# A change to a kernel

A Trainium2 kernel in raw Bass. Each change is traced through the code before it is run; then its result is given, and at the end why.

## The inputs

From the reference program:

~~~python
D_MODEL = 1024
BATCH = 1
SEQ = 256
DEPTH = 1
N_MIXERS = 2
ATT_HEADS = 8
ATT_HEAD_DIM = D_MODEL // ATT_HEADS
MOBA_BLOCK = 256
MOBA_TOPK = 3
MOBA_QUERY_CHUNK = 32
MLSTM_HEADS = 8
MLSTM_DV = D_MODEL // MLSTM_HEADS
MLSTM_DQK = MLSTM_DV // 2
MLSTM_CHUNK = 64
GATE_SOFTCAP = 15.0
D_FF = 4 * D_MODEL
RMS_EPS = 1e-6
N_ATTN_LAYERS = (DEPTH + N_MIXERS - 1) // N_MIXERS
N_MLSTM_LAYERS = DEPTH // N_MIXERS
DEPTH_2 = 2
N_A_LAYERS = DEPTH_2 // 2
N_B_LAYERS = DEPTH_2 - N_A_LAYERS
HGRN_EXPAND = 128
HGRN_HEADS = D_MODEL // HGRN_EXPAND
HGRN_DK = HGRN_EXPAND
HGRN_DV = D_MODEL // HGRN_HEADS
HGRN_D_KEY = HGRN_HEADS * HGRN_DK
HGRN_D_VAL = HGRN_HEADS * HGRN_DV
HGRN_CHUNK = 64
NSA_HEADS = 16
NSA_KV_HEADS = 4
NSA_GROUP = NSA_HEADS // NSA_KV_HEADS
NSA_HEAD_DIM = D_MODEL // NSA_HEADS
NSA_Q_WIDTH = NSA_HEADS * NSA_HEAD_DIM
N_BRANCH = 3
CMP_BLOCK = 32
CMP_STRIDE = 16
CMP_HIDDEN = 256
SEL_BLOCK = 64
N_SELECT = 16
WINDOW = 512
Q_BLOCK = 128
ROPE_THETA = 10000.0
def setup_inputs(seed=0):
    out = dict(first_inputs(seed))
    for name, value in second_inputs(seed + 1).items():
        if name != "x":
            out[name + "_2"] = value
    return out
def setup_inputs(seed=0):
    import zlib
    import numpy as np
    out = dict(_drawn_inputs(seed))
    spreads = {}
    factors = {'ada_b_2': 3.36,
     'norm_mix_2': 8.0,
     'norm_ffn_2': 8.0,
     'hgrn_out_norm_2': 8.0,
     'kv_ada_b_2': 8.0,
     'kv_norm_2': 28.311,
     'nsa_k_norm_2': 28.271,
     'cmp_pos_2': 34.426,
     'nsa_q_norm_2': 28.24}
    for name, (base, spread) in spreads.items():
        noise = np.random.default_rng([zlib.crc32(name.encode()), seed]).standard_normal(out[name].shape)
        drawn = base * np.exp(spread * noise) if base else spread * noise
        out[name] = __import__('jax').numpy.asarray(drawn.astype(out[name].dtype))
    for name, factor in factors.items():
        out[name] = (out[name] * factor).astype(out[name].dtype)
    return out
~~~

## The kernel

This version passes the check below. Parts that the changes do not touch are left out, as marked.

~~~python
from contextlib import ExitStack
import numpy as np
import concourse.bass as bass
from concourse import mybir
F32 = mybir.dt.float32
F32R = mybir.dt.float32r
BF16 = mybir.dt.bfloat16
ALU = mybir.AluOpType
ACT = mybir.ActivationFunctionType
AX = mybir.AxisListType.X
P = 128
T = 256
TT = T // P
D = 1024
KD = D // P
# ... lines 16 to 21 left out
NH, NKV, NG, DN = 16, 4, 4, 64
# ... lines 23 to 25 left out
CHID = 256
# ... lines 27 to 29 left out
Q_QKV = 0
Q_WO = Q_QKV + N_QKV
# ... lines 32 to 36 left out
Q_KVA = Q_NQ + 1
Q_KVB = Q_KVA + 1
Q_CMP = Q_KVB + 1
Q_NOUT = Q_CMP + 1
# ... lines 41 to 49 left out
A_QKV = 0
A_WO = A_QKV + N_QKV
# ... lines 52 to 58 left out
VR = {"mix_pre": 0, "ffn_pre": 8, "mix2": 16, "ffn2": 32, "kvn": 48, "c": 56, "pos": 64}
def constants():
    t = np.arange(P)
    ident = np.eye(P, dtype=np.float32)
# ... lines 63 to 90 left out
    bm = (t[:, None] // 16 == np.arange(8)[None, :]).astype(np.float32)
# ... lines 92 to 104 left out
def build(nc, a, out):
    with ExitStack() as ctx:
        def sb(name, shape, dt=F32):
            return ctx.enter_context(nc.sbuf_tensor(name, shape, dt))
        def sem(name):
            return ctx.enter_context(nc.semaphore(name))
        raw = sb("raw", [P, 4, 2048])
        whi = sb("whi", [P, 4, 2048], F32R)
        wlo = sb("wlo", [P, 4, 2048], F32R)
        adaw = sb("adaw", [P, 2, 2048])
        adaacc = sb("adaacc", [P, 512])
        xhi = sb("xhi", [P, KD, T], F32R)
        xlo = sb("xlo", [P, KD, T], F32R)
        hhi = sb("hhi", [P, 4, T], F32R)
        hlo = sb("hlo", [P, 4, T], F32R)
        res = sb("res", [P, TT, D])
        gain_b = sb("gain_b", [P, D])
        small = sb("small", [P, SMALL_W])
        vcol = sb("vcol", [P, 96])
        bcol = sb("bcol", [P, 4 * M_END])
        adacol = sb("adacol", [P, 4 * M_END])
        gs = sb("gs", [P, KD])
# ... lines 127 to 131 left out
        rstd = stat[:, 2:4]
# ... lines 133 to 135 left out
        identb = sb("identb", [P, P], BF16)
        causb = sb("causb", [P, 384], BF16)
        AR = 16592
        arena = sb("arena", [P, AR])
        psum = ctx.enter_context(nc.psum_tensor("psum", [P, 8, 512], F32))
        def cst(name):
            lo, hi_ = SMALL[name]
            return small[:, lo:hi_]
        ident = cst("ident")
        def area(lo, *shape):
            n = int(np.prod(shape))
            v = arena[:, lo:lo + n]
            if len(shape) == 1:
                return v
            names = "abcde"[:len(shape)]
            return v.rearrange(f"p ({' '.join(names)}) -> p {' '.join(names)}", **{k: s for k, s in zip(names, shape)})
# ... lines 152 to 154 left out
        vrow1 = area(11600, P)
        vrow2 = area(11728, P)
# ... lines 157 to 159 left out
        qkv = area(0, TT, 3 * D)
# ... lines 161 to 165 left out
        relu = area(0, TT, 512)
# ... lines 167 to 209 left out
        ksq = area(14800, 1024)
# ... lines 211 to 216 stand in the diff
        gat3 = area(14400, TT, 48)
        w2s = area(14544, 2, 2, DN)
        hidt = area(14800, CHID)
        hid = area(15056, 2, 124)
# ... lines 221 to 232 left out
        raw_full = [sem(f"raw_full{s}") for s in range(4)]
        hi_ready = [sem(f"hi_ready{s}") for s in range(4)]
        lo_ready = [sem(f"lo_ready{s}") for s in range(4)]
        used = [sem(f"used{s}") for s in range(4)]
        ada_full = [sem(f"ada_full{s}") for s in range(2)]
# ... lines 238 to 243 stand in the diff
        aff_ready = sem("aff_ready")
        p_sq, p_rstd, p_res = [sem("p_" + s) for s in ("sq", "rstd", "res")]
        evac_a, evac_d = sem("evac_a"), sem("evac_d")
        acc_done = sem("acc_done")
        act_done, gate_done, h_turned, h_sq, h_hi, h_lo = [sem(s) for s in ("act_done", "gate_done", "h_turned", "h_sq", "h_hi", "h_lo")]
        bg_turned, bg_saved = sem("bg_turned"), sem("bg_saved")
        a_qk, a_qks, a_s, a_m, a_e, a_pt, a_pts, a_o, a_os = [sem("a_" + s) for s in ("qk", "qks", "s", "m", "e", "pt", "pts", "o", "os")]
        t_turned, t_hi, t_x = sem("t_turned"), sem("t_hi"), sem("t_x")
# ... lines 252 to 260 left out
        k_ = {n: sem("k_" + n) for n in ("even", "evens", "wgh", "wgl", "flat", "hid", "hidst", "hidT", "hids", "kc", "kcs", "sq", "rs", "kcd", "kct", "kcts",
                                         "vb", "vbs", "krope", "kT", "kTs", "g", "gts", "gT", "gs", "gm", "qsq", "ksq", "qT", "qTs", "qr0", "qr1", "qrT", "qrTs",
                                         "cs", "cm", "ce", "cp", "cT", "cTs", "co", "cos", "tables", "clear", "free", "mask")}
        w_s, w_m, w_e, w_pt, w_pts, w_o, w_os, w_sum, v_one = [sem("w_" + s) for s in ("s", "m", "e", "pt", "pts", "o", "os", "sum", "one")]
# ... lines 265 to 270 left out
        UNITS = 2 * NH // 2
# ... lines 272 to 292 left out
        def _(sp):
# ... lines 294 to 321 left out
            def ada(w, half, m, nb):
# ... lines 323 to 326 left out
                sp.dma_start(dst, v[:, :, bass.ds(nb * 512, 512)]).then_inc(ada_full[half], 16)
# ... lines 328 to 330 left out
# ... lines 331 to 346 stand in the diff
            sp.dma_start(dist, a["k_dist"]).then_inc(dist_in, 16)
# ... lines 348 to 455 left out
        def _(pool):
# ... lines 457 to 465 left out
            def norm(j, i):
                pool.wait_ge(n_sq, 2 * j + i + 1)
                rsqrt(ss[:, i:i + 1], rstd[:, i:i + 1], stat[:, 40 + i:41 + i], mhalf[:, 0:1], 1.0 / D, n_rstd)
            def norms(j):
                for i in range(TT):
                    norm(j, i)
            def post(k, i):
                pool.wait_ge(p_sq, 2 * k + i + 1)
                rsqrt(stat[:, 36 + i:37 + i], stat[:, 38 + i:39 + i], stat[:, 42 + i:43 + i], mhalf[:, 0:1], 1.0 / D, p_rstd)
# ... lines 475 to 480 left out
            gp.dma_start(onb[:], a["hgrn_out_norm_2"][0].partition_broadcast(P)).then_inc(onb_in, 16)
# ... lines 482 to 488 stand in the diff
            post(1, 1)
            norms(2)
            pool.wait_ge(p_res, 4)
            gp.dma_start(lev, a["k_levels"]).then_inc(lev_in, 16)
            pool.wait_ge(n_x, 12)
# ... lines 494 to 533 left out
            gp.tensor_tensor(kcg, knb[:, 0, :], knb[:, 3, :], ALU.mult).then_inc(k_["clear"], 1)
# ... lines 535 to 576 left out
        def _(act):
# ... lines 578 to 580 left out
            def split(s, n, width=2048):
                act.wait_ge(raw_full[s], 32 * n + (32 - 32 * unsent[s]))
                if not isinstance(n, int) or n > 0:
                    act.wait_ge(used[s], n)
                sc.copy(whi[:, s, 0:width], raw[:, s, 0:width]).then_inc(hi_ready[s], 1)
# ... lines 586 to 588 left out
            def norm_high(k, i):
                for g in range(2):
                    act.wait_ge(n_affine, 4 * k + 2 * i + g + 1)
                    c = slice(i * P, (i + 1) * P)
                    sc.copy(xhi[:, 4 * g:4 * g + 4, c], xf[:, 4 * g:4 * g + 4, c]).then_inc(n_hi, 1)
            def post(k, i):
                if i == 0:
                    act.wait_ge(acc_done, k + 1)
                else:
                    act.wait_ge(used[3], ACC_END[k] + 1)
                sc.activation(junk[:, i, :], psum[:, 2 * i:2 * i + 2, :].rearrange("p b n -> p (b n)"), ACT.Square,
                              accum_out=stat[:, 36 + i:37 + i]).then_inc(p_sq, 1)
            def turn_high(k, b):
                act.wait_ge(t_turned, 4 * k + b + 1)
                sc.copy(xhi[:, 2 * b:2 * b + 2, :], psum[:, 4 + b, :].rearrange("p (k t) -> p k t", k=2)).then_inc(t_hi, 1)
            def turn(k):
                for b in range(4):
                    turn_high(k, b)
# ... lines 607 to 623 stand in the diff
            sc.copy(distb, dist[:, 0:384])
# ... lines 625 to 630 left out
# ... lines 631 to 637 stand in the diff
# ... lines 638 to 641 left out
                    sc.copy(qkT[:, h % 2, T:2 * T], psum[:, h % 2, T:2 * T]).then_inc(a_qks, 1)
# ... lines 643 to 651 left out
            turn(0)
# ... lines 653 to 668 stand in the diff
# ... lines 669 to 844 left out
            act.wait_ge(evac_d, G_KV + 2)
            act.wait_ge(k_["clear"], 1)
# ... lines 847 to 849 left out
# ... lines 850 to 866 stand in the diff
                act.wait_ge(w_m, u + 1)
                if u >= 2:
                    act.wait_ge(w_pt, u - 1)
                for j in range(2):
# ... lines 871 to 903 stand in the diff
# ... lines 904 to 907 left out
        def _(v):
            ve = nc.vector
            chain = Chain(v, dve)
            def split(s, n, width=2048):
                v.wait_ge(hi_ready[s], n + 1)
                ve.tensor_tensor(wlo[:, s, 0:width], raw[:, s, 0:width], whi[:, s, 0:width].bitcast(F32),
                                 ALU.subtract).then_inc(lo_ready[s], 1)
# ... lines 915 to 933 left out
            def mods(key, gain, upto, n=24):
# ... lines 935 to 937 left out
                ve.tensor_tensor(adacol[:, c:c + n], adacol[:, c:c + n], bcol[:, c:c + n], ALU.add).then_inc(aff_ready, 1)
                v.wait_ge(aff_ready, ("order", 0, 1, "kv", 2, 3).index(key))
                affine_cols(c, gain)
            def affine_cols(c, gain):
                chain(ve.tensor_copy(sh[:], adacol[:, c:c + 8]))
# ... lines 943 to 948 stand in the diff
                affine(k, j, i, 1, shift)
                low(k, i, 0)
                low(k, i, 1)
            def affine(k, j, i, g, shift=True):
                v.wait_ge(n_turned, 4 * j + 2 * i + g + 1)
                for q in range(4):
                    kt = 4 * g + q
                    src = psum[:, 4 + 2 * i + g, q * P:(q + 1) * P]
                    dst = xf[:, kt, i * P:(i + 1) * P]
                    if shift:
                        ins = ve.tensor_scalar(dst, src, gs[:, kt:kt + 1], sh[:, kt:kt + 1], ALU.mult, ALU.add)
                    else:
                        ins = ve.tensor_scalar(dst, src, gs[:, kt:kt + 1], None, ALU.mult)
                ins.then_inc(n_affine, 1)
            def low(k, i, g):
                v.wait_ge(n_hi, 4 * k + 2 * i + g + 1)
                c = slice(i * P, (i + 1) * P)
                ve.tensor_tensor(xlo[:, 4 * g:4 * g + 4, c], xf[:, 4 * g:4 * g + 4, c],
                                 xhi[:, 4 * g:4 * g + 4, c].bitcast(F32), ALU.subtract).then_inc(n_x, 1)
            def turn_low(k, b):
                v.wait_ge(t_hi, 4 * k + b + 1)
                ve.tensor_tensor(xlo[:, 2 * b:2 * b + 2, :], psum[:, 4 + b, :].rearrange("p (k t) -> p k t", k=2),
                                 xhi[:, 2 * b:2 * b + 2, :].bitcast(F32), ALU.subtract).then_inc(t_x, 1)
            def turn(k):
                for b in range(4):
                    turn_low(k, b)
            def evac(n, p, dst):
                v.wait_ge(used[2 * p + 1], n + 1)
                ve.tensor_copy(dst, psum[:, 2 * p + 1, 0:dst.shape[-1]]).then_inc(evac_d, 1)
# ... lines 978 to 990 left out
            def residual(k, i):
                gained(k, i)
                if k < 2:
                    v.wait_ge(p_rstd, 2 * k + i + 1)
                    ve.scalar_tensor_tensor(res[:, i, :], y[:, i, :], stat[:, 38 + i:39 + i], res[:, i, :],
                                            ALU.mult, ALU.add).then_inc(p_res, 1)
                else:
                    ve.tensor_tensor(res[:, i, :], res[:, i, :], y[:, i, :], ALU.add).then_inc(p_res, 1)
# ... lines 999 to 1011 stand in the diff
                for p in range(2):
# ... lines 1013 to 1019 stand in the diff
# ... lines 1020 to 1055 left out
            split(0, Q_FF1)
# ... lines 1057 to 1066 stand in the diff
                if prior is not None:
# ... lines 1068 to 1295 left out
            v.wait_ge(k_["flat"], 1)
            ve.tensor_tensor(nkd.rearrange("p i b h r d -> p (i b h) r d"), kr.rearrange("p x h d -> p (x h) d").unsqueeze(2).to_broadcast([P, 16, 2, DN]),
                             nst[:, 32:48].unsqueeze(2).unsqueeze(3).to_broadcast([P, 16, 2, DN]), ALU.mult).then_inc(k_["krope"], 1)
# ... lines 1299 to 1309 stand in the diff
                v.wait_ge(w_s, u + 1)
                if u >= 2:
# ... lines 1312 to 1317 stand in the diff
                o = psum[:, 6, 0:260].rearrange("p (i j d) -> p i j d", i=2, j=2)
# ... lines 1319 to 1328 left out
            def compressed(w):
                if w == 3:
                    v.wait_ge(k_["kc"], 1)
                    ve.tensor_copy(kcv[0:60, :, :], psum[0:60, 7, 256:384].rearrange("p (j d) -> p j d", j=2)).then_inc(k_["kcs"], 1)
# ... lines 1333 to 1389 stand in the diff
            up_starts(6, 5, 3)
# ... lines 1391 to 1397 left out
        def _(pe):
            te = nc.tensor
            def mm(dst, lhsT, rhs, start=True, stop=True, open_=False):
                return te.matmul(dst, lhsT, rhs, start=start, stop=stop, skip_group_check=open_)
            def three(dst, lhi, llo, s, c0, n, start, stop, open_=False):
                wh, wl = whi[:, s, c0:c0 + n], wlo[:, s, c0:c0 + n]
                mm(dst, lhi, wh, start, False, open_)
# ... lines 1405 to 1416 stand in the diff
                        kt = 2 * b + q
                        ins = te.transpose(psum[:, 4 + b, q * T + i * P:q * T + (i + 1) * P], x[:, i, kt * P:(kt + 1) * P], ident)
                ins.then_inc(t_turned, 1)
            def turn(k, x):
                for b in range(4):
                    turn_part(b, x)
            def item_ready(s, n):
                pe.wait_ge(lo_ready[s], n + 1)
# ... lines 1425 to 1438 left out
            def project_part(n, p, half, i, width=512):
                s = 2 * p + half
                for k in range(4):
                    kt = 4 * half + k
                    ins = three(psum[:, 2 * p + i, 0:width], xhi[:, kt, i * P:(i + 1) * P], xlo[:, kt, i * P:(i + 1) * P],
                                s, k * width, width, kt == 0, kt == KD - 1)
                if i == TT - 1:
# ... lines 1446 to 1452 stand in the diff
                        pe.wait_ge(n_x, 4 * fresh + 2 * i + half + 1)
# ... lines 1454 to 1456 left out
                for half in range(2):
# ... lines 1458 to 1468 stand in the diff
                                        s, k * D + f * 512, 512, kt == 0, kt == KD - 1)
                    if i == 1:
# ... lines 1471 to 1478 stand in the diff
                if late is not None:
# ... lines 1480 to 1504 left out
            def open_acc():
# ... lines 1506 to 1519 stand in the diff
# ... lines 1520 to 1522 left out
            pe.wait_ge(evac_a, G_HIN)
            pe.wait_ge(evac_d, G_HIN)
            for h in range(H1 + 3):
# ... lines 1526 to 1550 left out
                if 3 <= h:
# ... lines 1552 to 1558 left out
                    mm(o[:, P:T], pT1[:, g % 2, P:T], vv[:, 0, :], True, False)
# ... lines 1560 to 1566 stand in the diff
                    ins = three(psum[:, bank + i, :], xhi[:, kt, i * P:(i + 1) * P], xlo[:, kt, i * P:(i + 1) * P],
                                s, k * 512, 512, kt == 0, kt == KD - 1)
# ... lines 1569 to 1575 stand in the diff
                for i in range(TT):
                    for s in range(2):
                        item_ready(s, n)
                        pe.wait_ge(n_x, 4 * fresh + 2 * i + s + 1)
# ... lines 1580 to 1838 left out
            turned(lambda x, i: nkd[:, i, x // NKV, x % NKV, :, :].rearrange("p r d -> p (r d)"), "kT")
# ... lines 1840 to 1859 stand in the diff
                    pe.wait_ge(w_pts, u - 2)
# ... lines 1861 to 1867 stand in the diff
                       causb[:, 0:P].unsqueeze(1).to_broadcast([P, 2, P]), True, False, True)
                for c0, q0, n, k0 in ((0, 0, P, 0), (P, P, P, 0), (T, P, P, P)):
                    for j in range(2):
                        r = 64 * j
# ... lines 1872 to 1877 stand in the diff
                for j in range(2):
# ... lines 1879 to 1881 left out
            def values(u):
                g, b, hq, bank = unit(u)
                pe.wait_ge(w_pts, u + 1)
                wait(pe, w_os, u)
                for j in range(2):
                    x = pT2[u % 2][:, j, :]
                    for c, i, k, start, stop in ((0, 0, 0, True, True), (1, 1, 0, True, False), (2, 1, 1, False, True)):
                        for z in (0, 64):
                            o = psum[z:z + 64, 6, 130 * i + 65 * j:130 * i + 65 * j + 65]
                            ins = mm(o, x[:, c * P + z:c * P + z + 64], vaug[:, k, b, g, :], start, stop)
# ... lines 1892 to 1897 stand in the diff
# ... lines 1898 to 1904 left out
                elif w == 4:
                    pe.wait_ge(k_["kcs"], 1)
                    selv = cst("selv").rearrange("p (h m) -> p h m", h=2)
# ... lines 1908 to 1918 stand in the diff
                       maskb.unsqueeze(2).to_broadcast([P, TT, NH, 16]), True, False, True)
                    for i in range(TT):
                        for a2 in range(NH // 2):
                            for z in (0, 64):
# ... lines 1923 to 1929 stand in the diff
# ... lines 1930 to 1932 left out
                elif w in (UNITS - 1, UNITS):
# ... lines 1934 to 1939 stand in the diff
                            r = slice(64 * x, 64 * x + 64)
# ... lines 1941 to 1959 stand in the diff
# ... lines 1960 to 1974 left out
~~~

## The check

Each version is built for the chip and then run in the instruction-level simulator with its race detector on. The run must end, and the outputs must be finite and agree with the reference within bounds. A version can fail by a data race, a semaphore race, a deadlock, NaN or inf, wrong values, a read of memory that it has not written, or a refusal by the build. The simulator fills memory that was never written with NaN and refuses most reads of bytes that still belong to an earlier tile.

## Change 1, to the kernel above

~~~diff
--- before.py
+++ after.py
@@ -211,6 +211,7 @@
         nkd = area(10240, TT, 2, NKV, 2, DN)
         ob2 = area(0, TT, NH, DN)
         vbd = area(10240, 2, 8, DN)
+        vb = area(2048, 2, DN)
         fl = area(12288, 2, CB // 2, NCMP, NKV)
         pb2 = [area(12288 + 768 * j, 2, 384) for j in range(2)]
         nst = area(14208, 192)
@@ -238,6 +239,7 @@
         ada_used = [sem(f"ada_used{s}") for s in range(2)]
         ada_step, ada_turned, ada_saved = sem("ada_step"), sem("ada_turned"), sem("ada_saved")
         consts_in, x_in, vec_in = sem("consts_in"), [sem(f"x_in{i}") for i in range(TT)], sem("vec_in")
+        mix_in, mix_turned, gs_ready = sem("mix_in"), sem("mix_turned"), sem("gs_ready")
         vec_turned, vec_saved, c_ready, ones_set = sem("vec_turned"), sem("vec_saved"), sem("c_ready"), sem("ones_set")
         gain_in = sem("gain_in")
         n_sq, n_rstd, n_y, n_turned, n_affine, n_hi, n_x = [sem("n_" + s) for s in ("sq", "rstd", "y", "turned", "affine", "hi", "x")]
@@ -331,16 +333,8 @@
             sp.dma_start(small[:], a["k_small"]).then_inc(consts_in, 16)
             for i in range(TT):
                 sp.dma_start(res[:, i, :], a["x"][0].rearrange("(i p) d -> p i d", p=P)[:, i, :]).then_inc(x_in[i], 16)
-            for name, src in (("mix_pre", a["norm_mix_pre"]), ("ffn_pre", a["norm_ffn_pre"]), ("mix2", a["norm_mix_2"]),
-                              ("ffn2", a["norm_ffn_2"]), ("c", a["c_2"])):
-                r = src.rearrange("l (k p) -> (l k) p", p=P)
-                sp.dma_start(vrow1[VR[name]:VR[name] + r.shape[0], :], r).then_inc(vec_in, 16)
-            sp.dma_start(vrow1[VR["kvn"]:VR["kvn"] + 8, :], a["kv_norm_2"].rearrange("(k p) -> k p", p=P)).then_inc(vec_in, 16)
-            sp.dma_start(vrow1[VR["pos"]:VR["pos"] + 32, :],
-                         a["cmp_pos_2"].rearrange("j (a r) d -> (j a) (r d)", r=2)).then_inc(vec_in, 16)
-            sp.dma_start(vrow2[0:72, :], a["ada_b_2"][0:3].rearrange("l (k p) -> (l k) p", p=P)).then_inc(vec_in, 16)
-            sp.dma_start(vrow2[72:88, :], a["kv_ada_b_2"].rearrange("(k p) -> k p", p=P)).then_inc(vec_in, 16)
-            sp.dma_start(vrow2[88:112, :], a["ada_b_2"][3:4].rearrange("l (k p) -> (l k) p", p=P)).then_inc(vec_in, 16)
+            r = a["norm_mix_pre"].rearrange("l (k p) -> (l k) p", p=P)
+            sp.dma_start(vrow1[0:8, :], r).then_inc(mix_in, 16)
             w = a["attn_w_qkv"][0]
             for s in range(4):
                 wide(w, s, 0, s // 2)
@@ -482,7 +476,7 @@
             gp.dma_start(gain_b[:], a["norm_mix_post"][0].partition_broadcast(P)).then_inc(gain_in, 16)
             for i in range(TT):
                 post(0, i)
-                norm(1, i)
+            norms(1)
             pool.wait_ge(p_res, 2)
             gp.dma_start(gain_b[:], a["norm_ffn_post"][0].partition_broadcast(P)).then_inc(gain_in, 16)
             post(1, 0)
@@ -607,17 +601,27 @@
             def evac(n, p, dst):
                 act.wait_ge(used[2 * p + 1], n + 1)
                 sc.copy(dst, psum[:, 2 * p, 0:dst.shape[-1]]).then_inc(evac_a, 1)
+            for name, src in (("ffn_pre", a["norm_ffn_pre"]), ("mix2", a["norm_mix_2"]), ("ffn2", a["norm_ffn_2"]), ("c", a["c_2"])):
+                r = src.rearrange("l (k p) -> (l k) p", p=P)
+                sc.dma_start(vrow1[VR[name]:VR[name] + r.shape[0], :], r).then_inc(vec_in, 16)
+            sc.dma_start(vrow1[VR["kvn"]:VR["kvn"] + 8, :], a["kv_norm_2"].rearrange("(k p) -> k p", p=P)).then_inc(vec_in, 16)
+            sc.dma_start(vrow1[VR["pos"]:VR["pos"] + 32, :],
+                         a["cmp_pos_2"].rearrange("j (a r) d -> (j a) (r d)", r=2)).then_inc(vec_in, 16)
+            sc.dma_start(vrow2[0:72, :], a["ada_b_2"][0:3].rearrange("l (k p) -> (l k) p", p=P)).then_inc(vec_in, 16)
+            sc.dma_start(vrow2[72:88, :], a["kv_ada_b_2"].rearrange("(k p) -> k p", p=P)).then_inc(vec_in, 16)
+            sc.dma_start(vrow2[88:112, :], a["ada_b_2"][3:4].rearrange("l (k p) -> (l k) p", p=P)).then_inc(vec_in, 16)
+            split(0, Q_QKV)
+            norm_high(0, 0)
+            split(1, Q_QKV)
+            norm_high(0, 1)
+            act.wait_ge(vec_turned, 1)
+            sc.copy(vcol[:], psum[:, 2, 0:96]).then_inc(vec_saved, 1)
+            sc.copy(bcol[:], psum[:, 2, 128:128 + 112]).then_inc(vec_saved, 1)
+            for s in (2, 3):
+                split(s, Q_QKV)
             for i in range(TT):
                 act.wait_ge(x_in[i], 16)
                 sc.activation(y[:, i, :], res[:, i, :], ACT.Square, accum_out=ss[:, i:i + 1]).then_inc(n_sq, 1)
-            act.wait_ge(vec_turned, 1)
-            sc.copy(vcol[:], psum[:, 0, 0:96]).then_inc(vec_saved, 1)
-            sc.copy(bcol[:], psum[:, 0, 128:128 + 112]).then_inc(vec_saved, 1)
-            split(0, Q_QKV)
-            norm_high(0, 0)
-            norm_high(0, 1)
-            for s in (1, 2, 3):
-                split(s, Q_QKV)
             act.wait_ge(vec_saved, 1)
             sc.activation(cact[:], vcol[:, VR["c"]:VR["c"] + 8], ACT.Silu).then_inc(c_ready, 1)
             act.wait_ge(dist_in, 16)
@@ -631,7 +635,9 @@
             with act.Fori(0, N_QKV) as t:
                 for p in range(2):
                     split(2 * p, t + 1)
-                    evac(t + Q_QKV, p, qkv[:, 0, bass.ds(t * 1024 + p * 512, 512)])
+                    act.wait_ge(used[2 * p + 1], t + (Q_QKV + 1))
+                    act.wait_ge(n_rstd, 1)
+                    sc.mul(qkv[:, 0, bass.ds(t * 1024 + p * 512, 512)], psum[:, 2 * p, :], rstd[:, 0:1]).then_inc(evac_a, 1)
                     split(2 * p + 1, t + 1)
             for h in range(H1 + 1):
                 if h < H1:
@@ -653,16 +659,17 @@
             split(0, Q_FF1)
             split(1, Q_FF1)
             post(0, 0)
+            norm_high(1, 0)
+            post(0, 1)
             norm_square(1, 0)
-            post(0, 1)
+            norm_high(1, 1)
             norm_square(1, 1)
-            norm_high(1, 0)
-            norm_high(1, 1)
             def mlp1(t, first=False, last=False):
                 split(0, t + (Q_FF1 + 1))
                 act.wait_ge(used[1], t + (Q_FF1 + 1))
                 for i in range(TT):
-                    sc.activation(relu[:, i, :], psum[:, (0 if first else 4) + i, :], ACT.Relu).then_inc(act_done, 1)
+                    act.wait_ge(n_rstd, 2 + i + 1)
+                    sc.activation(relu[:, i, :], psum[:, (0 if first else 4) + i, :], ACT.Relu, scale=rstd[:, i:i + 1]).then_inc(act_done, 1)
                 split(1, t + (Q_FF1 + 1))
                 split(2, t + Q_FF1)
                 for b in range(2):
@@ -850,17 +857,6 @@
             act.wait_ge(used[1], Q_KVB + 1)
             sc.copy(vaug[:, 0, :, :, 0:DN].rearrange("p b h d -> p (b h) d"), psum[:, 0, :].rearrange("p (x d) -> p x d", d=DN)).then_inc(evac_a, 1)
             turned_save("kT", nkT.rearrange("p b h t -> p (b h) t"))
-            act.wait_ge(k_["hid"], 1)
-            act.wait_ge(k_["clear"], 2)
-            for j in range(2):
-                r = slice(64 * j, 64 * j + 60)
-                ins = sc.activation(hidt[r, :], psum[r, 2, 0:CHID], ACT.Silu)
-            ins.then_inc(k_["hidst"], 1)
-            for s in (2, 3):
-                act.nop().then_inc(hi_ready[s], 1)
-                unsent[s] = 1
-            for s in range(4):
-                act.nop().then_inc(hi_ready[s], 1)
             def weights(u):
                 g, b, hq, bank = unit(u)
                 m = nst[:, 8 * (u % 2):8 * (u % 2) + 4].rearrange("p (j i) -> p j i", j=2)
@@ -871,33 +867,53 @@
                     sc.activation(pb2[u % 2][:, j, 0:P], psum[:, bank + j, 0:P], ACT.Exp, bias=m[:, j, 0:1])
                     ins = sc.activation(pb2[u % 2][:, j, P:384], psum[:, bank + j, P:384], ACT.Exp, bias=m[:, j, 1:2])
                 ins.then_inc(w_e, 1)
+            weights(0)
+            weights(1)
+            act.wait_ge(k_["hid"], 1)
+            act.wait_ge(k_["clear"], 2)
+            for j in range(2):
+                r = slice(64 * j, 64 * j + 60)
+                ins = sc.activation(hidt[r, :], psum[r, 4, 0:CHID], ACT.Silu)
+            ins.then_inc(k_["hidst"], 1)
+            for s in (2, 3):
+                act.nop().then_inc(hi_ready[s], 1)
+                unsent[s] = 1
+            for s in range(4):
+                act.nop().then_inc(hi_ready[s], 1)
             def weights_save(u):
                 g, b, hq, bank = unit(u)
                 act.wait_ge(w_pt, u + 1)
                 if u >= 2:
                     act.wait_ge(w_o, u - 1)
                 sc.copy(pT2[u % 2], psum[:, bank:bank + 2, 0:384]).then_inc(w_pts, 1)
-            weights(0)
             for w in range(1, UNITS + 1):
-                if w < UNITS:
+                if 1 < w < UNITS:
                     weights(w)
                 weights_save(w - 1)
                 if w == 1:
                     act.wait_ge(k_["hidT"], 1)
                     sc.copy(hid, psum[:, 7, 0:256].rearrange("p (h c) -> p h c", h=2)[:, :, 0:124]).then_inc(k_["hids"], 1)
-                elif w == 4:
-                    split(0, Q_NOUT)
-                elif w == 10:
+                elif w in (2, 3, 4, 5):
+                    if w == 2:
+                        act.wait_ge(raw_full[0], 32 * Q_NOUT + 32 - 32 * unsent[0])
+                        act.wait_ge(used[0], Q_NOUT)
+                    c = slice(512 * (w - 2), 512 * (w - 1))
+                    ins = sc.copy(whi[:, 0, c], raw[:, 0, c])
+                    if w == 5:
+                        ins.then_inc(hi_ready[0], 1)
+                elif w == 9:
                     act.wait_ge(k_["cm"], 1)
                     sc.activation(pc, pc, ACT.Exp).then_inc(k_["ce"], 1)
-                elif w == 11:
-                    split(1, Q_NOUT)
-                elif w == 13:
+                elif w == 14:
                     act.wait_ge(k_["cT"], 1)
                     sc.copy(pcT.rearrange("p j t -> p (j t)"), psum[:, 7, :]).then_inc(k_["cTs"], 1)
+            turn_high(2, 0)
+            turn_high(2, 1)
+            split(1, Q_NOUT)
+            turn_high(2, 2)
+            turn_high(2, 3)
             split(2, Q_NOUT)
             split(3, Q_NOUT)
-            turn(2)
             split(0, Q_F2B)
             up_starts(Q_F2B, 6, 5)
             mlp2(0, Q_F2B, HT_F2B, first=True)
@@ -943,6 +959,7 @@
                 chain(ve.scalar_tensor_tensor(gs[:], adacol[:, c + 8:c + 16], 1.0, vcol[:, gain:gain + 8], ALU.add, ALU.mult))
             def norm_scale(j, i):
                 v.wait_ge(n_rstd, 2 * j + i + 1)
+                v.wait_ge(n_sq, 2 * j + i + 1)
                 ve.tensor_scalar(y[:, i, :], res[:, i, :], rstd[:, i:i + 1], None, ALU.mult).then_inc(n_y, 1)
             def normed_tile(k, j, i, shift=True):
                 affine(k, j, i, 0, shift)
@@ -999,13 +1016,17 @@
             def gate_save(k, bank=4):
                 v.wait_ge(bg_turned, k + 1)
                 ve.tensor_copy(gain_b[:, :], psum[:, bank:bank + 2, :].rearrange("p b n -> p (b n)")).then_inc(bg_saved, 1)
-            v.wait_ge(vec_saved, 1)
-            chain(ve.tensor_copy(gs[:], vcol[:, 0:8]))
-            norm_scale(0, 0)
-            norm_scale(0, 1)
-            normed_tile(0, 0, 0, False)
+            v.wait_ge(mix_turned, 1)
+            chain(ve.tensor_copy(gs[:], psum[:, 0, 0:8]))
+            v.nop().then_inc(gs_ready, 1)
+            affine(0, 0, 0, 0, False)
+            affine(0, 0, 0, 1, False)
+            split(0, Q_QKV)
+            low(0, 0, 0)
+            low(0, 0, 1)
+            split(1, Q_QKV)
             normed_tile(0, 0, 1, False)
-            for s in range(4):
+            for s in (2, 3):
                 split(s, Q_QKV)
             v.wait_ge(c_ready, 1)
             def qkv_step(t):
@@ -1013,7 +1034,10 @@
                     split(2 * p, t + 1)
                     if p == 0:
                         ada(t, 0)
-                    evac(t + Q_QKV, p, qkv[:, 1, bass.ds(t * 1024 + p * 512, 512)])
+                    v.wait_ge(used[2 * p + 1], t + (Q_QKV + 1))
+                    v.wait_ge(n_rstd, 2)
+                    ve.tensor_scalar(qkv[:, 1, bass.ds(t * 1024 + p * 512, 512)], psum[:, 2 * p + 1, :], rstd[:, 1:2], None,
+                                     ALU.mult).then_inc(evac_d, 1)
                     split(2 * p + 1, t + 1)
                     if p == 0:
                         ada(t, 1)
@@ -1057,10 +1081,8 @@
             ada_save(A_WO)
             split(1, Q_FF1)
             residual(0, 0)
-            norm_scale(1, 0)
+            normed_tile(1, 1, 0, False)
             residual(0, 1)
-            normed_tile(1, 1, 0, False)
-            norm_scale(1, 1)
             normed_tile(1, 1, 1, False)
             def mlp1(t, m=None, prior=None, more=None):
                 split(0, t + (Q_FF1 + 1))
@@ -1299,11 +1321,6 @@
             v.wait_ge(used[1], Q_KVB + 1)
             ve.tensor_copy(vaug[:, 1, :, :, 0:DN].rearrange("p b h d -> p (b h) d"), psum[:, 1, :].rearrange("p (x d) -> p x d", d=DN)).then_inc(evac_d, 1)
             gate_save(2, 0)
-            v.wait_ge(k_["hid"], 1)
-            for s in (2, 3):
-                v.nop().then_inc(lo_ready[s], 1)
-            for s in range(4):
-                v.nop().then_inc(lo_ready[s], 1)
             def maxima(u):
                 g, b, hq, bank = unit(u)
                 m = nst[:, 8 * (u % 2):8 * (u % 2) + 4].rearrange("p (j i) -> p j i", j=2)
@@ -1312,6 +1329,13 @@
                     v.wait_ge(w_e, u - 1)
                 ve.tensor_reduce(m[:, :, 0], psum[:, bank:bank + 2, 0:P], AX, ALU.max, negate=True)
                 ve.tensor_reduce(m[:, :, 1], psum[:, bank:bank + 2, P:384], AX, ALU.max, negate=True).then_inc(w_m, 1)
+            maxima(0)
+            maxima(1)
+            v.wait_ge(k_["hid"], 1)
+            for s in (2, 3):
+                v.nop().then_inc(lo_ready[s], 1)
+            for s in range(4):
+                v.nop().then_inc(lo_ready[s], 1)
             def scaled(u):
                 g, b, hq, bank = unit(u)
                 r = nst[:, 4 + 8 * (u % 2):8 + 8 * (u % 2)].rearrange("p (i j) -> p i j", j=2)
@@ -1333,57 +1357,65 @@
                     v.wait_ge(k_["kcs"], 1)
                     chain(ve.tensor_tensor(kcd[0:60, 0, :], kcv[0:60, 0, :], kcv[0:60, 0, :], ALU.mult))
                     ve.tensor_reduce(nst[0:60, 160:161], kcd[0:60, 0, :], AX, ALU.add).then_inc(k_["sq"], 1)
-                elif w == 5:
-                    v.wait_ge(k_["vb"], 1)
-                    for j in range(2):
-                        ins = ve.tensor_tensor(vbd[:, j, :, :], psum[:, 7, DN * j:DN * j + DN].unsqueeze(1).to_broadcast([P, 8, DN]),
-                                               cst("bm").unsqueeze(2).to_broadcast([P, 8, DN]), ALU.mult)
-                    ins.then_inc(k_["vbs"], 1)
+                elif w == 4:
                     v.wait_ge(k_["rs"], 3)
                     for j in range(2):
                         ins = ve.scalar_tensor_tensor(kcd[0:60, j, :], kcv[0:60, 0, :], nst[0:60, 161:162], kcg[0:60, :], ALU.mult, ALU.mult)
                     ins.then_inc(k_["kcd"], 1)
-                elif w == 7:
+                elif w == 5:
+                    v.wait_ge(k_["vb"], 1)
+                    chain(ve.tensor_copy(vb, psum[:, 7, 0:2 * DN].rearrange("p (j d) -> p j d", j=2)))
                     v.wait_ge(k_["kct"], 1)
                     for r in range(2):
                         ins = ve.tensor_copy(kcB[64 * r:64 * r + 64, :, r, 0:NCMP],
                                              psum[64 * r:64 * r + 64, 7, 128:188].rearrange("p (c h) -> p h c", h=NKV))
                     ins.then_inc(k_["kcts"], 1)
-                elif w == 9:
+                elif w == 6:
                     v.wait_ge(k_["cs"], 1)
                     chain(ve.tensor_tensor(pc, psum[:, 7, :].rearrange("p (x c) -> p x c", c=16),
                                            nst[:, 96:128].unsqueeze(2).to_broadcast([P, TT * NH, 16]), ALU.mult))
+                elif w == 7:
                     chain(ve.tensor_reduce(ng, pc, AX, ALU.max))
+                elif w == 8:
                     ve.tensor_tensor(pc, pc, ng.unsqueeze(2).to_broadcast([P, TT * NH, 16]), ALU.subtract).then_inc(k_["cm"], 1)
-                elif w == 11:
+                elif w in (9, 13):
+                    j = (w - 9) // 4
+                    ve.tensor_tensor(vbd[:, j, :, :], vb[:, j, :].unsqueeze(1).to_broadcast([P, 8, DN]),
+                                     cst("bm").unsqueeze(2).to_broadcast([P, 8, DN]), ALU.mult).then_inc(k_["vbs"], 1)
+                elif w == 10:
                     v.wait_ge(k_["ce"], 1)
                     chain(ve.tensor_reduce(ng, pc, AX, ALU.add))
+                elif w == 11:
                     chain(ve.reciprocal(ng, ng))
                     v.wait_ge(k_["gm"], 1)
                     chain(ve.tensor_tensor(ng.rearrange("p (i h) -> p i h", i=TT), ng.rearrange("p (i h) -> p i h", i=TT), gat3[:, :, 0:NH], ALU.mult))
+                elif w == 12:
                     ve.tensor_tensor(pc, pc, ng.unsqueeze(2).to_broadcast([P, TT * NH, 16]), ALU.mult).then_inc(k_["cp"], 1)
-                elif w == 4:
-                    split(0, Q_NOUT)
-                elif w == 12:
-                    split(1, Q_NOUT)
                 elif w in (UNITS - 1, UNITS):
                     i = w - (UNITS - 1)
                     bank = unit(UNITS - 3 + i)[3]
                     v.wait_ge(k_["co"], i + 1)
                     v.wait_ge(w_sum, 2 * NKV - 2)
-                    v.wait_ge(w_os, w - 1)
+                    v.wait_ge(w_os, UNITS - 2)
                     o = ob2[:, i, :, :].rearrange("p (j x h) d -> p x j (h d)", j=2, x=2)
                     ve.tensor_tensor(o, o, psum[:, bank:bank + 2, :].rearrange("p x (j n) -> p x j n", j=2), ALU.add).then_inc(k_["cos"], 1)
-            maxima(0)
             for w in range(UNITS + 2):
-                if w + 1 < UNITS:
+                if 1 < w + 1 < UNITS:
                     maxima(w + 1)
+                if w == UNITS:
+                    compressed(w)
                 if w >= 2:
                     scaled(w - 2)
-                compressed(w)
-            turn(2)
-            for s in (2, 3):
-                split(s, Q_NOUT)
+                if w != UNITS:
+                    compressed(w)
+            turn_low(2, 0)
+            split(0, Q_NOUT)
+            turn_low(2, 1)
+            split(1, Q_NOUT)
+            turn_low(2, 2)
+            turn_low(2, 3)
+            split(2, Q_NOUT)
+            split(3, Q_NOUT)
             mods(3, VR["ffn2"] + 8, M_END)
             split(0, Q_F2B)
             split(1, Q_F2B)
@@ -1405,12 +1437,21 @@
                 mm(dst, lhi, wl, False, False, open_)
                 return mm(dst, llo, wh, False, stop, open_)
             def norm(j, i):
-                pe.wait_ge(n_y, 2 * j + i + 1)
+                if j == 0:
+                    pe.wait_ge(x_in[i], 16)
+                elif j == 1:
+                    pe.wait_ge(p_res, i + 1)
+                else:
+                    pe.wait_ge(n_y, 2 * (j - 2) + i + 1)
+                x = y if j > 1 else res
                 for kt in range(KD):
                     g, q = kt // 4, kt % 4
-                    ins = te.transpose(psum[:, 4 + 2 * i + g, q * P:(q + 1) * P], y[:, i, kt * P:(kt + 1) * P], ident)
+                    ins = te.transpose(psum[:, 4 + 2 * i + g, q * P:(q + 1) * P], x[:, i, kt * P:(kt + 1) * P], ident)
                     if q == 3:
                         ins.then_inc(n_turned, 1)
+            def keep(n, bank):
+                for _ in range(n):
+                    mm(psum[:, bank, 0:384], identb[:], causb[:])
             def turn_part(b, x):
                 for q in range(2):
                     for i in range(TT):
@@ -1446,7 +1487,9 @@
                     ins.then_inc(used[s], 1)
                 return ins
             def project_tiles(n, j, fresh, width=512):
+                keep(28, 6)
                 norm(j, 0)
+                keep(12, 6)
                 for i in range(TT):
                     for half in range(2):
                         item_ready(half, n)
@@ -1458,11 +1501,13 @@
                     item_ready(2 + half, n)
                     for i in range(TT):
                         project_part(n, 1, half, i, width)
-            def accumulate(n, turned, m=None, middle=None, gated=None, late=None):
+            def accumulate(n, turned, m=None, middle=None, gated=None, late=None, next_norm=None, early_high=False):
                 def part(s, i):
                     item_ready(s, n)
                     pe.wait_ge(t_x, 4 * turned + s + 1)
                     for f in range(2):
+                        if f == 1 and i == 1 and s == 3 and next_norm is not None:
+                            norm(next_norm, 0)
                         for k in range(2):
                             kt = 2 * s + k
                             ins = three(psum[:, 2 * i + f, :], xhi[:, kt, i * P:(i + 1) * P], xlo[:, kt, i * P:(i + 1) * P],
@@ -1471,8 +1516,28 @@
                         ins.then_inc(used[s], 1)
                     elif s == 3:
                         ins.then_inc(acc_done, 1)
-                part(0, 0)
-                part(0, 1)
+                if early_high:
+                    pe.wait_ge(hi_ready[0], n + 1)
+                    for low in (False, True):
+                        for i in range(TT):
+                            if low:
+                                item_ready(0, n)
+                            else:
+                                pe.wait_ge(t_x, 4 * turned + 1)
+                            for f in range(2):
+                                for k in range(2):
+                                    o = psum[:, 2 * i + f, :]
+                                    xh, xl = [x[:, k, i * P:(i + 1) * P] for x in (xhi, xlo)]
+                                    wh, wl = [w[:, 0, k * D + f * 512:k * D + f * 512 + 512] for w in (whi, wlo)]
+                                    if low:
+                                        ins = mm(o, xh, wl, False, False)
+                                    else:
+                                        mm(o, xh, wh, k == 0, False)
+                                        mm(o, xl, wh, False, False)
+                    ins.then_inc(used[0], 1)
+                else:
+                    part(0, 0)
+                    part(0, 1)
                 if late is not None:
                     late(2)
                 part(1, 0)
@@ -1506,14 +1571,25 @@
                 for b in range(4):
                     mm(psum[:, b, :], zrow[0:1, 0:P], zrow[0:1, :], True, False, True)
             pe.wait_ge(consts_in, 16)
-            pe.wait_ge(vec_in, 16 * 10)
-            te.transpose(psum[:, 0, 0:96], vrow1[0:96, :], ident[0:96, 0:96])
-            te.transpose(psum[:, 0, 128:240], vrow2[0:112, :], ident[0:112, 0:112]).then_inc(vec_turned, 1)
+            norm(0, 0)
+            pe.wait_ge(mix_in, 16)
+            te.transpose(psum[:, 0, 0:8], vrow1[0:8, :], ident[0:8, 0:8]).then_inc(mix_turned, 1)
+            norm(0, 1)
+            pe.wait_ge(vec_in, 16 * 9)
+            te.transpose(psum[:, 2, 0:96], vrow1[0:96, :], ident[0:96, 0:96])
+            te.transpose(psum[:, 2, 128:240], vrow2[0:112, :], ident[0:112, 0:112]).then_inc(vec_turned, 1)
+            pe.wait_ge(gs_ready, 1)
+            for i in range(TT):
+                for half in range(2):
+                    item_ready(half, Q_QKV)
+                    pe.wait_ge(n_x, 2 * i + half + 1)
+                    project_part(Q_QKV, 0, half, i)
+            pe.wait_ge(vec_saved, 2)
+            for half in range(2):
+                item_ready(2 + half, Q_QKV)
+                for i in range(TT):
+                    project_part(Q_QKV, 1, half, i)
             pe.wait_ge(ones_set, 1)
-            norm(0, 0)
-            norm(0, 1)
-            pe.wait_ge(vec_saved, 2)
-            project(Q_QKV, 0, fresh=0)
             ada(A_QKV)
             with pe.Fori(1, N_QKV) as t:
                 project(t + Q_QKV, 2 * t)
@@ -1560,7 +1636,7 @@
                     mm(o[:, P:T], pT1[:, g % 2, T:384], vv[:, 1, :], False, True).then_inc(a_o, 1)
             pe.wait_ge(a_os, H1)
             turn(0, ob1)
-            accumulate(Q_WO, 0, A_WO)
+            accumulate(Q_WO, 0, A_WO, next_norm=1)
             def up_part(n, s, i, bank):
                 for k in range(4):
                     kt = 4 * s + k
@@ -1569,7 +1645,10 @@
                 if i == 1:
                     ins.then_inc(used[s], 1)
             def up_tiles(n, j, fresh, gated=None, gates=0, saved=None):
-                norm(j, 0)
+                if j > 1:
+                    norm(j, 0)
+                if gated is None:
+                    keep(20, 6)
                 if gated is not None:
                     pe.wait_ge(p_res, 2 * j)
                     gate(gated, gates, 2)
@@ -1840,20 +1919,6 @@
             pe.wait_ge(evac_a, G_END)
             pe.wait_ge(evac_d, G_END)
             gate(2, 2, 0)
-            for s, n in ((2, Q_KVB), (3, Q_KVB), (0, Q_CMP), (1, Q_CMP)):
-                pe.wait_ge(raw_full[s], 32 * n + 32)
-            pe.wait_ge(k_["flat"], 1)
-            for k in range(16):
-                for j in range(2):
-                    s = 2 - 2 * j + k // 8
-                    w1 = raw[:, s, :].rearrange("p (k n) -> p k n", k=8)[:, k % 8, :]
-                    ins = mm(psum[64 * j:64 * j + 60, 2, 0:CHID], fl[:, j, k, :, :].rearrange("p c h -> p (c h)"), w1, k == 0, k == 15)
-                    if k % 8 == 7:
-                        ins.then_inc(used[s], 1)
-            pe.wait_ge(used[1], Q_CMP + 1)
-            for s in (2, 3):
-                pe.nop().then_inc(used[s], 1)
-            pe.nop().then_inc(k_["hid"], 1)
             def heads_scores(u):
                 g, b, hq, bank = unit(u)
                 if u >= 3:
@@ -1861,7 +1926,7 @@
                 elif u == 0:
                     pe.wait_ge(bg_saved, 3)
                     pe.wait_ge(k_["kTs"], 4)
-                elif u == 1:
+                elif u == 2:
                     pe.wait_ge(k_["hidst"], 1)
                 for j in range(2):
                     mm(psum[:, bank + j, :].rearrange("p (c n) -> p c n", c=2)[:, :, 0:P], identb[:],
@@ -1872,6 +1937,24 @@
                         ins = mm(psum[:, bank + j, c0:c0 + n], nqrT[r:r + 64, hq // 2, q0:q0 + P], nkT[r:r + 64, b, g, k0:k0 + n],
                                  False, c0 == T, True)
                 ins.then_inc(w_s, 1)
+            pe.wait_ge(v_one, 1)
+            heads_scores(0)
+            heads_scores(1)
+            for s, n in ((2, Q_KVB), (3, Q_KVB), (0, Q_CMP), (1, Q_CMP)):
+                pe.wait_ge(raw_full[s], 32 * n + 32)
+            pe.wait_ge(k_["flat"], 1)
+            pe.wait_ge(k_["kTs"], 1)
+            for k in range(16):
+                for j in range(2):
+                    s = 2 - 2 * j + k // 8
+                    w1 = raw[:, s, :].rearrange("p (k n) -> p k n", k=8)[:, k % 8, :]
+                    ins = mm(psum[64 * j:64 * j + 60, 4, 0:CHID], fl[:, j, k, :, :].rearrange("p c h -> p (c h)"), w1, k == 0, k == 15)
+                    if k % 8 == 7:
+                        ins.then_inc(used[s], 1)
+            pe.wait_ge(used[1], Q_CMP + 1)
+            for s in (2, 3):
+                pe.nop().then_inc(used[s], 1)
+            pe.nop().then_inc(k_["hid"], 1)
             def weights_turn(u):
                 g, b, hq, bank = unit(u)
                 pe.wait_ge(w_e, u + 1)
@@ -1892,6 +1975,7 @@
                 ins.then_inc(w_o, 1)
             def compressed(w):
                 if w == 0:
+                    pe.wait_ge(k_["hidst"], 1)
                     for hh in range(2):
                         ins = te.transpose(psum[:, 7, hh * P:hh * P + 124], hidt[0:124, hh * P:(hh + 1) * P], ident[0:124, 0:124])
                     ins.then_inc(k_["hidT"], 1)
@@ -1908,11 +1992,10 @@
                     for j in range(2):
                         ins = mm(psum[:, 7, DN * j:DN * j + DN], selv[0:60, j, :], kcv[0:60, 1, :])
                     ins.then_inc(k_["vb"], 1)
-                elif w == 6:
-                    pe.wait_ge(k_["vbs"], 1)
+                elif w == 5:
                     pe.wait_ge(k_["kcd"], 1)
                     te.transpose(psum[:, 7, 128:188], kcd[0:60, :, :].rearrange("p j d -> p (j d)"), ident[0:60, 0:60]).then_inc(k_["kct"], 1)
-                elif w == 8:
+                elif w == 6:
                     pe.wait_ge(k_["kcts"], 1)
                     pe.wait_ge(k_["mask"], 1)
                     mm(psum[:, 7, :].rearrange("p (i h c) -> p i h c", i=TT, h=NH), identb[:],
@@ -1923,7 +2006,7 @@
                                 ins = mm(psum[z:z + 64, 7, 256 * i + 32 * a2:256 * i + 32 * a2 + 32], nqT[:, a2, i * P + z:i * P + z + 64],
                                          kcB[:, 2 * a2 // NG, :, :].rearrange("p r c -> p (r c)"), False, i == 1 and a2 == NH // 2 - 1, True)
                     ins.then_inc(k_["cs"], 1)
-                elif w == 12:
+                elif w == 13:
                     pe.wait_ge(k_["cp"], 1)
                     pcf = pc.rearrange("p (i j h) c -> p i j (h c)", i=TT, j=2)
                     for i in range(TT):
@@ -1934,6 +2017,7 @@
                     i = w - (UNITS - 1)
                     bank = unit(UNITS - 3 + i)[3]
                     pe.wait_ge(k_["cTs"], 1)
+                    pe.wait_ge(k_["vbs"], 2)
                     pe.wait_ge(w_pts, UNITS - 2 + i)
                     for j in range(2):
                         for x in range(2):
@@ -1941,19 +2025,24 @@
                             ins = mm(psum[:, bank + x, j * T:(j + 1) * T], pcT[r, 2 * i + j, :],
                                      vbd[r, j, 4 * x:4 * x + 4, :].rearrange("p h d -> p (h d)"))
                     ins.then_inc(k_["co"], 1)
-            pe.wait_ge(v_one, 1)
-            heads_scores(0)
             for w in range(UNITS + 2):
                 if 1 <= w <= UNITS:
                     weights_turn(w - 1)
-                if w + 1 < UNITS:
+                if 1 < w + 1 < UNITS:
                     heads_scores(w + 1)
                 compressed(w)
+                if w == UNITS + 1:
+                    pe.wait_ge(k_["cos"], TT)
+                    pe.wait_ge(w_sum, 4)
+                    for b in range(2):
+                        turn_part(b, ob2.rearrange("p i h d -> p i (h d)"))
                 if w >= 2:
                     values(w - 2)
-            pe.wait_ge(w_sum, 2 * NKV)
-            turn(2, ob2.rearrange("p i h d -> p i (h d)"))
-            accumulate(Q_NOUT, 2)
+            def late_ob(b):
+                pe.wait_ge(w_sum, 2 * NKV if b == 3 else 2 * NKV - 2)
+                pe.wait_ge(w_os, UNITS)
+                turn_part(b, ob2.rearrange("p i h d -> p i (h d)"))
+            accumulate(Q_NOUT, 2, late=late_ob, early_high=True)
             mlp2(Q_F2B, HT_F2B, 2 * N_FF2, 5, 6, 3, 3)
 _INS = ["x", "norm_mix_pre", "norm_mix_post", "norm_ffn_pre", "norm_ffn_post", "w_up", "w_down", "attn_w_qkv", "attn_w_o",
         "c_2", "ada_w_2", "ada_b_2", "norm_mix_2", "norm_ffn_2", "hgrn_w_in_2", "hgrn_out_norm_2", "hgrn_w_out_2",
~~~

### Trace

1. Hunks in order.
 - New view `vb = area(2048, 2, DN)`. New semaphores `mix_in`, `mix_turned`, `gs_ready`.
 - SP keeps only the `norm_mix_pre` load. Nine vector loads move to the Act queue.
 - Pool runs `norms(1)` after both `post(0, i)`.
 - Act: new start order. Vectors are saved from bank 2, and the squares come late.
 - Act and DVE scale qkv by `rstd` at evacuation. Relu gets `scale=rstd`.
 - Act: `norm_high(1, 0)` runs earlier. `weights(0)` and `weights(1)` now stand before the `k_["hid"]` wait. `hidt` is read from bank 4.
 - DVE: new start, no `norm_scale` for j = 0 and 1, `maxima(0)` and `maxima(1)` before `k_["hid"]`, a redistributed `compressed`, and interleaved tail splits.
 - PE: `norm` transposes `res` for j < 2. `keep` writes bank 6. `accumulate` gains `next_norm` and `early_high`. Scores 0 and 1 precede the hidden-layer matmuls, which move to bank 4. The final turns are spread out.

2. Vector loads. Act issues 4 + 1 + 1 + 3 = 9 DMAs on `vec_in`, and PE waits 16 * 9. Rows 0 to 7 of `vrow1` come under `mix_in`, which PE waits for before the first transpose of them. Rows 8 to 95 come from ffn_pre, mix2, ffn2, kvn, c and pos. All 96 rows and the 112 rows of `vrow2` are written before they are read.

3. Start banks. `norm(0, 0)` writes banks 4 and 5, `norm(0, 1)` writes 6 and 7, the mix transpose writes bank 0, and the vector transposes write bank 2. Projection p = 0 writes banks 0 and 1 after `gs_ready`, and p = 1 writes banks 2 and 3 after `vec_saved` reaches 2. The `gs_ready` increment is on a nop, which a sequencer may fire early. The copy before it goes through `chain`, whose body is not printed; in the printed lines a dependent read follows its uses, so it evidently waits.

4. Does the start deadlock? DVE runs affine 1 and 2, then split 0. Act runs split 0, then `norm_high(0, 0)` at `n_affine` 1 and 2, then split 1. DVE low needs `n_hi` 1 and 2, and split 1 needs `hi_ready[1]` = 1. Tile 1 repeats with 3 and 4. PE reaches `vec_turned` with no wait on Act but for the nine vector loads, which Act issues before its first wait. Every wait is supplied.

5. The removed DVE wait on `vec_saved`: `vcol` is next read after `v.wait_ge(c_ready, 1)`. Act raises `c_ready` only after its own `act.wait_ge(vec_saved, 1)`. Covered.

6. The qkv scaling. Bank 2p is tile 0 and takes `rstd[:, 0:1]` after `n_rstd` 1. Bank 2p+1 is tile 1 and takes `rstd[:, 1:2]` after `n_rstd` 2. A per-row factor commutes with the projection. Relu waits for `2 + i + 1`, and a positive scale before Relu gives the same value. The values hold.

7. Early `norm(1, 0)`. It stands before the f = 1 matmuls of part (3, 1). It waits for `p_res` 1, which needs `acc_done` from part (3, 0), already issued. Act then writes `xhi` columns 0 to 127 while PE still reads columns 128 to 255. The ranges are disjoint. The place of `ada(m)` inside `accumulate` is left out; DVE's `ada_save(A_WO)` precedes `residual(0, 0)`, so that point stays open.

8. `norm_scale` now counts from j = 2, and PE waits `2 * (j - 2) + i + 1`. For j = 2 that is 1 and 2, as incremented. For `keep` in `up_tiles`, bank 6 was last read by `turn_high(0, 2)` and `turn_low(0, 2)`, and PE has passed `t_x` 3 by then. The other call sites' earlier readers are partly left out.

9. NSA start, PE side. Printed order: `heads_scores(0)`, `heads_scores(1)`, the `flat` wait, then 32 matmuls that read `fl[:, j, k, :, :]` and write bank 4, then `k_["hid"]`. The u == 2 wait on `hidst` guards bank 4 if unit 2 uses banks 4 and 5, as the three-deep `w_pts, u - 2` wait suggests.

10. NSA start, Act side. `weights(0)` and `weights(1)` now come before `act.wait_ge(k_["hid"], 1)`. What do they write? `pb2 = [area(12288 + 768 * j, 2, 384) ...]`: pb2[0] is arena 12288 to 13055 and pb2[1] is 13056 to 13823, counted in fp32 columns.

11. What is `fl`? `fl = area(12288, 2, CB // 2, NCMP, NKV)`. PE runs k to 15, so CB // 2 is 16. Each slice has 60 rows, so NCMP * NKV is 60. The size is 2 * 16 * 60 = 1920, giving 12288 to 14207, which ends exactly where `nst = area(14208, 192)` begins. Both `pb2` slots lie wholly inside `fl`. pb2[0] covers j = 0, k = 0 to 12 (780 columns per 13 slices), and pb2[1] covers the rest of j = 0 and much of j = 1.

12. Could another wait order these writes after the reads? `weights(u)` waits for `w_m` at u + 1, and `w_pt` only for u >= 2. `w_m` comes from `maxima(u)`, which waits for `w_s` at u + 1 and now precedes DVE's `k_["hid"]` wait. `w_s` comes from the last matmul of `heads_scores(u)`, which PE issues before the hidden-layer matmuls. The chain score, maxima, Exp therefore never passes through the reads of `fl`. In the version before, Act's `k_["hid"]` wait stood ahead of `weights(0)` and supplied that order; that wait is now behind both calls.

13. Does timing save it? PE goes from score 1 straight to the 32 fp32 matmuls once the raw loads and `flat` are in. Act and DVE run in parallel with it. Engines are ordered only by semaphores, so Exp writes to `fl` columns while PE may still have to read them. The writer of `fl`, which raises `flat`, may likewise be unordered with the Exp writes. Overwritten `fl` would also give a wrong hidden layer, but the unordered pair is there on any schedule.

14. Remaining places. `vb` at 2048 to 2175 lies just past `ob2`, which ends at 2047; other tenants are left out. `vbs` rises at w = 9 and 13, and PE waits for 2. `kct` at w = 5 writes bank 7 columns 128 to 187, and DVE's copy into `vb` reads columns 0 to 127 of the same bank, but only after `scaled(3)`, which follows PE's `values(3)` and so that transpose. At w = 6 PE rewrites bank 7 after `kcts`, which follows the `vb` copy through `chain`. `early_high` starts each bank with k == 0 and ends without a stop, as part 0 did. The tail splits match in order: Act turn 0, turn 1, split 1; DVE low 0, split 0, low 1, split 1.

15. Ranking. The writes into `pb2` over a live `fl` are unordered on every schedule, whatever the hidden lines elsewhere say. The open place of `ada(m)` is only possible. The forecast is a data race in SBUF between Act's Exp writes (`weights(0)`, `weights(1)`) and PE's reads of `fl`.

Verdict before the run: it fails with a data race (chance of passing: 5 in 100).

### Result

The version failed with a data race.

~~~text
RaceCondition: Single-core race (core 0)
WRITE(arena) without proper synchronization with prior op READ(arena) which is PE instruction #3782, but this WRITE is only synchronized with PE instructions through #3773.
Prior Instruction I-7166 :  PE Matmult wait:S[k_kTs]>=1 out=[dt.float32@psum_set+2048:[[4096, 60], [1, 256]]] in=[dt.float32@raw_set+4096:[[8192, 128], [1, 256]], dt.float32@arena_set+12288:[[16592, 128], [1, 60]]] start_tensor_calc=True stop_tensor_calc=False tile_size=(128, 64) tile_position=(0, 0) 
Current Instruction I-1658 : ACT Activation wait:S[w_m]>=1 out=[dt.float32@arena_set+12288:[[16592, 128], [1, 128]]] in=[dt.float32@psum_set:[[4096, 128], [1, 128]], dt.float32@arena_set+14208:[[16592, 128], [1, 1]], 1, 0] func=ActivationFunctionType.Exp 
~~~

## Trying a fix

Steps 10 to 12 found it. WRITE I-1658 is `weights(0)`'s Exp at arena 12288; prior READ I-7166 (#3782) is the first `fl` matmul. Act's synchronization reaches only #3773, consistent with unit 0's last score, eight before. Both weights need the order that `k_["hid"]` gives.

~~~diff
--- before.py
+++ after.py
@@ -868,6 +868,4 @@
                     ins = sc.activation(pb2[u % 2][:, j, P:384], psum[:, bank + j, P:384], ACT.Exp, bias=m[:, j, 1:2])
                 ins.then_inc(w_e, 1)
-            weights(0)
-            weights(1)
             act.wait_ge(k_["hid"], 1)
             act.wait_ge(k_["clear"], 2)
@@ -881,4 +879,6 @@
             for s in range(4):
                 act.nop().then_inc(hi_ready[s], 1)
+            weights(0)
+            weights(1)
             def weights_save(u):
                 g, b, hq, bank = unit(u)
~~~

PE raises `hid` after the last `fl` read, so both Exp groups now follow every such read. PE does not wait for `w_e` before `hid` or before its `hidst` wait, and DVE's two maxima need only the scores, so no cycle appears. No count or space changes. The early scores and maxima stay. The remaining risk is a second fault that the first hid, in left-out lines or in the moved `compressed` steps. Chance of passing: 77 in 100.

The patched version passed the check.

The passing run confirms the cause and the patch, though it was not run on a chip. The fault is cured, at the price of no longer overlapping the first two Exps with the hidden-layer matmuls; the early scores and maxima stay. Placing both calls behind the `clear` wait, Silu and nops is slightly more order than `hid` alone. "eight before" is off: #3773 is nine before #3782, with unit 1's eight score matmuls fitting between.

## Why change 1 failed

The rule, from the Trainium skill's architecture page: engines run in parallel and only semaphores order them. The kernel before was protected three times: Act waited for `hid` before `weights(0)`, DVE waited for `hid` before `maxima(0)`, and PE issued the hidden matmuls before the scores. A chip could feed PE overwritten `fl` values, so the harm is real there too.

The trace in hindsight. The forecast before the first run was right, and steps 10 to 12 decided it. The size 1920 and both `pb2` ranges recount correctly. Step 11 is slightly off in saying that pb2[0] covers k = 0 to 12: its 768 columns hold twelve slices of 60 and 48 columns of the slice k = 12, whose last 12 columns lie in pb2[1].

Step 13 is false in part: the writer of `fl` "may likewise be unordered with the Exp writes". DVE passes the printed `v.wait_ge(k_["flat"], 1)` before `maxima(0)`, so `w_m` carries that order to Act; only the reads were open.

Step 3 guessed at `chain`; steps 7 and 8 left the place of `ada(m)` and some bank 6 readers open; step 9 inferred the banks of unit 2. The failing result settles none of these, but the patched version keeps those lines and passed, so the check does not object to them.

To carry over. When work is moved ahead of a semaphore wait to overlap another engine, list every scratch buffer that the moved work writes, compute its range in the shared arena, and check that the remaining order still covers the last read or write of anything overlaid there.
